# A change to a kernel

A Trainium2 kernel in Tile. Each change is traced through the code before it is run; then its result is given, and at the end why.

## The inputs

From the reference program:

~~~python
D_MODEL = 1024
BATCH = 1
SEQ = 1024
DEPTH = 1
CHUNK = 64
Q_BLOCK = 128
GDN_HEADS = D_MODEL // 256
GDN_DK = 128
GDN_DV = 128
GDN_WIDTH = GDN_HEADS * GDN_DV
FOX_HEADS = D_MODEL // 128
FOX_DH = 64
FOX_WIDTH = FOX_HEADS * FOX_DH
CONV_W = 4
D_FF = 4 * D_MODEL
D_PLE = 256
LN_EPS = 1e-5
NORM_EPS = 1e-6
ALPHA = (2.0 * DEPTH) ** 0.25
BETA_INIT = (8.0 * DEPTH) ** -0.25
GDN_QK = GDN_HEADS * GDN_DK
GDN_QKV = 2 * GDN_QK + GDN_WIDTH
OFF_Z = GDN_QKV
OFF_BETA = OFF_Z + GDN_WIDTH
OFF_A = OFF_BETA + GDN_HEADS
OFF_FOX = OFF_A + GDN_HEADS
OFF_F = OFF_FOX + 3 * FOX_WIDTH
D_IN = OFF_F + FOX_HEADS
kernel_name = 'hybrid_gdn_fox_deepnorm_block'
_first_inputs = setup_inputs
_narrow_inputs = setup_inputs
~~~

The reference program's inputs, by name, type and shape:

~~~text
x: float32 [1, 1024, 1024]
p: float32 [1, 1, 1024, 256]
ln_in_g: float32 [1024]
ln_in_b: float32 [1024]
w_in: float32 [1, 1024, 3600]
conv_w: float32 [1, 4, 1536]
a_log: float32 [1, 4]
dt_bias: float32 [1, 4]
gdn_norm_g: float32 [1, 128]
b_f: float32 [1, 8]
fox_norm_g: float32 [1, 64]
w_out: float32 [1, 1024, 1024]
ln1_g: float32 [1, 1024]
ln1_b: float32 [1, 1024]
w_up: float32 [1, 1024, 4096]
w_down: float32 [1, 4096, 1024]
w_ple: float32 [1, 256, 1024]
w_ple_gate: float32 [1, 1024, 1024]
b_ple_gate: float32 [1, 1024]
ln2_g: float32 [1, 1024]
ln2_b: float32 [1, 1024]
~~~

## The kernel

This version passes the check below. Parts that the changes do not touch are left out, as marked.

~~~python
from contextlib import ExitStack
import concourse.bass as bass
import concourse.tile as tile
from concourse import mybir
from concourse.masks import make_identity
from concourse._compat import with_exitstack
F32 = mybir.dt.float32
F32R = mybir.dt.float32r
BF16 = mybir.dt.bfloat16
I32 = mybir.dt.int32
AF = mybir.ActivationFunctionType
ALU = mybir.AluOpType
P = 128
T = 1024
D = 1024
NT = T // P
NK = D // P
GH = 4
FH = 8
DH = 64
# ... lines 21 to 24 left out
LN_EPS = 1e-5
NORM_EPS = 1e-6
BIG = 1.0e30
def _sl(i, n=P):
    return slice(i * n, (i + 1) * n)
@with_exitstack
def tile_block(ctx: ExitStack, tc: tile.TileContext, x, p, ln_in_g, ln_in_b, w_in, conv_w, a_log, dt_bias,
# ... lines 32 to 34 left out
    PS = bass.MemoryType.PSUM
    x, p, out = x[0], p[0, 0], out[0]
    w_in, conv_w, a_log, dt_bias = w_in[0], conv_w[0], a_log[0], dt_bias[0]
    w_out, w_up, w_down, w_ple, w_ple_gate = w_out[0], w_up[0], w_down[0], w_ple[0], w_ple_gate[0]
    def tt(eng, o, a, b, op):
        eng.tensor_tensor(out=o, in0=a, in1=b, op=op)
    def stt(o, a, s, b, op0, op1):
        nc.vector.scalar_tensor_tensor(out=o, in0=a, scalar=s, in1=b, op0=op0, op1=op1)
    def split_lo(eng, lo, src, hi):
        eng.tensor_tensor(out=lo, in0=src, in1=hi.bitcast(F32), op=ALU.subtract)
    cpool = ctx.enter_context(tc.tile_pool(name="const", bufs=1))
    spool = ctx.enter_context(tc.tile_pool(name="small", bufs=2))
    ast = ExitStack()
    apool = ast.enter_context(tc.tile_pool(name="act", bufs=1, reuse_waits="tile"))
    def rsqrt(y, v):
        n = v.shape[-1]
        a = spool.tile([P, 64], F32, tag="nwt", name="nwt")[:, :n]
        nc.vector.tensor_scalar(out=y.bitcast(I32), in0=v.bitcast(I32), scalar1=1, scalar2=None,
                                op0=ALU.logical_shift_right)
        nc.vector.tensor_scalar(out=y.bitcast(I32), in0=y.bitcast(I32), scalar1=-1.0,
                                scalar2=float(0x5F3759DF), op0=ALU.mult, op1=ALU.add)
        if n == 1:
            nc.vector.tensor_scalar(out=a, in0=v, scalar1=-0.5, scalar2=None, op0=ALU.mult)
            b = spool.tile([P, 1], F32, tag="nwb", name="nwb")
            for _ in range(3):
                stt(b, y, y, a, ALU.mult, ALU.mult)
                stt(y, b, 1.5, y, ALU.add, ALU.mult)
            return
        for _ in range(3):
            tt(nc.vector, a, y, y, ALU.mult)
            stt(a, a, -0.5, v, ALU.mult, ALU.mult)
            stt(y, a, 1.5, y, ALU.add, ALU.mult)
# ... lines 67 to 80 left out
        act_hi.append(apool.tile([P, 4, NK, P], F32R, tag=f"act_hi{n}", name=f"act_hi{n}"))
        act_lo.append(apool.tile([P, 4, NK, P], F32R, tag=f"act_lo{n}", name=f"act_lo{n}"))
# ... lines 83 to 107 left out
    wst = ExitStack()
    wpool = wst.enter_context(tc.tile_pool(name="wstream", bufs=2, reuse_waits="tile"))
    def ln_stats(xt, i=None, st=None):
        if st is None:
            st = spool.tile([P, 2, 6], F32, tag="st", name="st")
        for i in range(2) if i is None else (i,):
            nc.vector.bn_stats(out=st[:, i, :], in_=xt[:, _sl(i, 512)])
        return st
    def ln_rows(xt, g_b, b_b, o, how="dve", st=None):
        st = ln_stats(xt) if st is None else st
        mv = spool.tile([P, 2], F32, tag="mv", name="mv")
        nc.vector.bn_aggr(out=mv, in_=st)
        ve = spool.tile([P, 2], F32, tag="ve", name="ve")
        nc.vector.tensor_scalar(out=ve[:, 0:1], in0=mv[:, 1:2], scalar1=LN_EPS, scalar2=None, op0=ALU.add)
        rsqrt(ve[:, 1:2], ve[:, 0:1])
        if how == "dve":
            stt(o, xt, mv[:, 0:1], g_b, ALU.subtract, ALU.mult)
            for i in range(2):
                cs = _sl(i, 512)
                stt(o[:, cs], o[:, cs], ve[:, 1:2], b_b[:, cs], ALU.mult, ALU.add)
        else:
            stt(ve[:, 0:1], mv[:, 0:1], -1.0, ve[:, 1:2], ALU.mult, ALU.mult)
            nc.scalar.activation(out=o, in_=xt, func=AF.Identity, scale=ve[:, 1:2], bias=ve[:, 0:1])
            tt(nc.vector if how == "spread" else nc.gpsimd, o, o, g_b, ALU.mult)
            tt(nc.gpsimd, o, o, b_b, ALU.add)
    def to_act(src, t):
        for half in range(2):
# ... lines 135 to 137 left out
            hi = act_hi[t // 4][:, t % 4, half * 4:half * 4 + 4]
            nc.scalar.copy(out=hi, in_=ps)
            split_lo(nc.vector, act_lo[t // 4][:, t % 4, half * 4:half * 4 + 4], ps, hi)
    pdst = ExitStack()
    psd = pdst.enter_context(tc.tile_pool(name="psd", bufs=3, space=PS))
    pxs = ExitStack()
    psx = pxs.enter_context(tc.tile_pool(name="psa", bufs=5, space=PS, reuse_waits="tile"))
    def pj(name):
        return psd.tile([P, 512], F32, tag="pj", name=name)
    def sm(name):
        return psx.tile([P, 512], F32, tag="sm", name=name)
    def load_w(src, name):
        raw = wpool.tile([P, NK, P], F32, tag="w_raw", name=name + "_raw")
        nc.sync.dma_start(out=raw, in_=src.rearrange("(k q) c -> q k c", q=P))
        wh = wpool.tile([P, NK, P], F32R, tag="w_hi", name=name + "_hi")
        wl = wpool.tile([P, NK, P], F32R, tag="w_lo", name=name + "_lo")
        nc.scalar.copy(out=wh, in_=raw)
        split_lo(nc.gpsimd, wl, raw, wh)
        return wh, wl
    def w_split(src, name, eng):
        raw = wpool.tile([P, NK, P], F32, tag="w_raw", name=name + "_raw").rearrange("q a b -> q (a b)")
        nc.sync.dma_start(out=raw, in_=src)
        wh = wpool.tile([P, NK, P], F32R, tag="w_hi", name=name + "_hi").rearrange("q a b -> q (a b)")
        wl = wpool.tile([P, NK, P], F32R, tag="w_lo", name=name + "_lo").rearrange("q a b -> q (a b)")
        nc.scalar.copy(out=wh, in_=raw)
# ... lines 163 to 176 left out
    with tc.tile_pool(name="start", bufs=2, reuse_waits="tile") as stp:
# ... lines 178 to 205 left out
        def load_wv(k0):
            for k in range(k0, k0 + 4):
                raw = stp.tile([P, 520], F32, tag="wv_raw", name=f"wvr{k}", bufs=4)
# ... lines 209 to 217 left out
        def ple_prep(half):
            for k in range(2):
# ... lines 220 to 222 left out
                hi = pth[:, k, _sl(half, 512)]
# ... lines 224 to 270 left out
        ps = sm("ps_cols")
# ... lines 272 to 276 left out
    def col_stage(kp):
# ... lines 278 to 313 left out
        ps = sm("ps_cum")
        nc.tensor.matmul(ps[:, 0:96], upper, lgf, start=True, stop=True)
        nc.tensor.matmul(ps[:, 128:224], ones, lgf, start=True, stop=True)
        rows = kp.tile([P, P], F32, tag="rows", name="rows", bufs=1)
# ... lines 318 to 329 left out
        rv = rows[:, 32:96].rearrange("q (h t) -> q h t", t=8)
# ... lines 331 to 333 left out
        rt = kp.tile([P, P], F32, tag="rt", name="rt", bufs=1)
        nc.vector.tensor_copy(out=rt, in_=ps2[:, 0:P])
        nc.sync.dma_start(out=row_spill, in_=rt)
    with tc.tile_pool(name="colst", bufs=1, side="right") as kp:
        col_stage(kp)
    pxs.close()
    cst = ExitStack()
    cp = cst.enter_context(tc.tile_pool(name="conv", bufs=2, reuse_waits="tile"))
    def conv_silu(col, ti):
        edge = spool.tile([P, 3], F32, tag="edge", name="edge")
        for n, ps in proj_ch(col, f"g{ti}"):
            o = cp.tile([P, 512], F32, tag="cv", name="cv", bufs=3)
# ... lines 346 to 353 left out
            th = cp.tile([P, 512], F32, tag="th", name="th", bufs=3)
# ... lines 355 to 361 left out
    def fox_proj(pr):
        for w in range(2):
            for n, ps in proj_ch(2056 + w * 512 + pr * P, f"f{'qk'[w]}{pr}"):
                st = cp.tile([P, 512], F32, tag="cv", name="fst", bufs=3)
# ... lines 366 to 371 left out
        for n, ps in proj_ch(1536 + h * P, f"gz{h}"):
            sz = cp.tile([P, 512], F32, tag="cv", name="sz", bufs=3)
# ... lines 374 to 379 left out
    gst = ExitStack()
    gp = gst.enter_context(tc.tile_pool(name="gdn", bufs=2, reuse_waits="tile"))
    gr = gst.enter_context(tc.tile_pool(name="gdnr", bufs=2, side="right", reuse_waits="tile"))
    psx = pxs.enter_context(tc.tile_pool(name="psg", bufs=5, space=PS, reuse_waits="tile"))
# ... lines 384 to 391 left out
    def gdn_a(hp):
# ... lines 393 to 398 left out
        for h in hs:
            c = H[h]
            c["ka"] = gr.tile([P, 3, 8, P], F32, tag="ka", name=f"ka{h}", bufs=2)
# ... lines 402 to 421 left out
                        nc.tensor.transpose(ps[:, i], c["ka"][:, w, half * 4 + i], ident)
# ... lines 423 to 427 left out
        rr = gr.tile([P, 32], F32, tag="rr", name=f"rr{hp}")
# ... lines 429 to 444 left out
                    nc.tensor.matmul(ps[:, i], c["ka"][:, 0, ch], c["ka"][:, 0:2, ch], start=True, stop=True)
# ... lines 446 to 484 left out
    def gdn_b(hp):
        hs = (2 * hp, 2 * hp + 1)
        for lvl in range(2):
            for half in range(2):
# ... lines 489 to 498 left out
                for h in hs:
                    c, pm = H[h], pms[h]
                    tm, ttm = c["tm"], c["ttm"]
                    if lvl == 0:
                        ps1 = sm("ps_tp").rearrange("q (c i) -> q c i", i=P)
                        for i in range(4):
                            nc.tensor.matmul(ps1[:, i], ttm[:, half * 4 + i], pm[:, i], start=True, stop=True)
                    ps2 = sm("ps_ttp").rearrange("q (c i) -> q c i", i=P)
                    for i in range(4):
                        nc.tensor.matmul(ps2[:, i], pm[:, i], ttm[:, half * 4 + i], start=True, stop=True)
                    if lvl == 0:
                        tt(nc.vector, tm[:, cs], tm[:, cs], ps1, ALU.subtract)
                    tt(nc.vector, ttm[:, cs], ttm[:, cs], ps2, ALU.subtract)
    def gdn_chain(hp):
# ... lines 513 to 516 left out
        for ch in range(8):
            if ch:
                for h in hs:
                    c = H[h]
                    ps = sm("ps_ks")
                    nc.tensor.matmul(ps[:, 0:P], c["ka"][:, 0, ch], S[h], start=True, stop=True)
                    stt(c["vb"][:, ch], ps[:, 0:P], neg[:, h * 8 + ch:h * 8 + ch + 1], c["vb"][:, ch], ALU.mult, ALU.add)
            for h in hs:
                c = H[h]
                ps = sm("ps_vn")
# ... lines 527 to 529 left out
            if ch:
                for h in hs:
                    pss[h] = sm("ps_o")
                    nc.tensor.matmul(pss[h][:, 0:P], H[h]["qd"][:, ch], S[h], start=True, stop=False)
            if ch < 7:
                for h in hs:
                    c = H[h]
                    ps = sm("ps_s")
# ... lines 538 to 540 left out
                    else:
                        stt(S[h], S[h], egl[:, h * 8 + ch:h * 8 + ch + 1], ps[:, 0:P], ALU.mult, ALU.add)
            for h in hs:
                c = H[h]
                ps = sm("ps_o") if ch == 0 else pss[h]
                nc.tensor.matmul(ps[:, 0:P], c["ka"][:, 2, ch], vn[h], start=(ch == 0), stop=True)
                nc.scalar.activation(out=c["vb"][:, ch], in_=ps[:, 0:P], func=AF.Copy, scale=c["rq"][:, ch:ch + 1])
# ... lines 548 to 557 left out
        rsqrt(ro, ssf)
        for j, h in enumerate(hs):
            vb = H[h]["vb"]
            for half in range(2):
                cs = slice(half * 4, half * 4 + 4)
                tt(nc.vector if half else nc.gpsimd, vb[:, cs], vb[:, cs],
                   ro[:, 8 * j + half * 4:8 * j + half * 4 + 4].unsqueeze(2).to_broadcast([P, 4, P]), ALU.mult)
# ... lines 565 to 584 left out
    gst.close()
    pxs.close()
    fst = ExitStack()
    fp = fst.enter_context(tc.tile_pool(name="fox", bufs=2, reuse_waits="tile"))
    fh = [fst.enter_context(tc.tile_pool(name=f"foxh{j}", bufs=1, reuse_waits="tile")) for j in range(2)]
    fvp = fst.enter_context(tc.tile_pool(name="foxv", bufs=2, reuse_waits="tile"))
    frs = ExitStack()
    fr = frs.enter_context(tc.tile_pool(name="foxr", bufs=2, side="right", reuse_waits="tile"))
    psf = pxs.enter_context(tc.tile_pool(name="psf", bufs=2, space=PS, reuse_waits="tile"))
    def fox_load(h):
        pr, j = h // 2, h % 2
        raw = [fp.tile([P, T], F32, tag="qk_raw", name=f"qkr{h}_{w}", bufs=2) for w in range(2)]
        for w in range(2):
            for half in range(2):
                nc.sync.dma_start(out=raw[w][_sl(half, 64)], in_=qk_spill[w, pr, _sl(j, 64), :])
        qa = fh[j].tile([P, T], F32R, tag="qa", name=f"qa{h}")
        ka = fh[j].tile([P, T], F32R, tag="ka", name=f"ka{h}")
        kl = fh[j].tile([P, T], F32R, tag="kl", name=f"kl{h}")
        nc.scalar.copy(out=qa, in_=raw[0])
        split_lo(nc.vector, qa[64:128], raw[0][64:128], qa[64:128])
        nc.gpsimd.tensor_copy(out=ka, in_=raw[1])
        split_lo(nc.gpsimd, kl, raw[1], ka)
        cb = fh[j].tile([P, T], F32, tag="cb", name=f"cb{h}")
        nc.sync.dma_start(out=cb, in_=row_spill[32 + h * 8:40 + h * 8, :].rearrange("c i -> (c i)").partition_broadcast(P))
        return qa, ka, kl, cb
    def fox_values(pr):
        raw = fp.tile([P, 8, 2, DH], F32, tag="qk_raw", name=f"vr{pr}", bufs=2)
        nc.sync.dma_start(out=raw.rearrange("q t a d -> q t (a d)"),
                          in_=v_spill[:, _sl(pr)].rearrange("(t q) c -> q t c", q=P))
        va = []
        for j in range(2):
            va.append(fvp.tile([P, 8, 2, DH], F32R, tag="va", name=f"va{pr}_{j}", bufs=3))
            nc.scalar.copy(out=va[j][:, :, 0], in_=raw[:, :, j])
            split_lo(nc.gpsimd, va[j][:, :, 1], raw[:, :, j], va[j][:, :, 0])
        return va
    heads, pairs, tiles = {}, {}, {}
    def fox_a(h, r):
        j = h % 2
        qa, ka, kl, cb = heads[h]
        W = (r + 1) * P
        s = tiles[h, r] = fr.tile([P, T], F32, tag="s", name="s", bufs=2)
        m = fr.tile([P, 2], F32, tag="m", name="m", bufs=4)
        cut = min(W, 512) if W != 640 else 384
        for i, (n0, n1) in enumerate([(0, max(cut, 256)), (cut, W)][:1 + (W > 512)]):
            e = min(W, n1)
            diag = n0 <= r * P < n1
            ps = psf.tile([P, 512], F32, tag="sc", name="ps_sc")
            nc.tensor.matmul(ps[:, :n1 - n0], qa[:, _sl(r)], ka[:, n0:n1], start=True, stop=False)
            nc.tensor.matmul(ps[:, :n1 - n0], qa[:, _sl(r)], kl[:, n0:n1], start=False, stop=not diag)
            if diag:
                nc.tensor.matmul(ps[:, r * P - n0:(r + 1) * P - n0], identb, mask_f, start=False, stop=True)
            nc.vector.tensor_tensor_reduce(out=s[:, n0:e], in0=ps[:, :e - n0], in1=cb[:, n0:e], scale=1.0,
                                           scalar=3.0e38 if i == 0 else m[:, 0:1],
                                           op0=ALU.add, op1=ALU.min, accum_out=m[:, i:i + 1])
        nc.scalar.activation(out=s[:, :W], in_=s[:, :W], func=AF.Exp, bias=m[:, i:i + 1], scale=-1.0,
                             accum_out=pairs[h // 2][2][:, r, j:j + 1])
    def fox_b(h, r):
        g, rr = r // 2, r % 2
        nk = 2 * g + 2
        s = tiles.pop((h, r))
        if rr == 0:
            kmax = 4 if g < 2 else 8
            pool = fvp if kmax == 4 else fr
            pth = pool.tile([P, kmax, 2, P], F32R, tag=f"pt_hi{kmax}", name=f"pth{h}_{g}", bufs=1)
            ptl = pool.tile([P, kmax, 2, P], F32R, tag=f"pt_lo{kmax}", name=f"ptl{h}_{g}", bufs=1)
# ... lines 650 to 653 left out
        for k0 in range(0, r + 1, 4):
            kn = min(4, r + 1 - k0)
            pt = psf.tile([P, 512], F32, tag="pt", name="ps_pt").rearrange("q (c i) -> q c i", i=P)
            for i in range(kn):
                nc.tensor.transpose(pt[:, i], s[:, _sl(k0 + i)], ident)
            hi = pth[:, k0:k0 + kn, rr]
            nc.scalar.copy(out=hi, in_=pt[:, :kn])
            split_lo(nc.vector, ptl[:, k0:k0 + kn, rr], pt[:, :kn], hi)
    def fox_c(h, g):
        j = h % 2
        nk = 2 * g + 2
        va, osb, _ = pairs[h // 2]
        pth, ptl = tiles.pop((h, "c", g))
        po = psf.tile([P, 512], F32, tag="av", name="ps_av", bufs=1)
        for kb in range(nk):
            for i, pt in enumerate((pth, ptl)):
                nc.tensor.matmul(po[:, 0:256], va[j][:, kb].rearrange("q a d -> q (a d)"),
# ... lines 671 to 673 left out
        nc.scalar.copy(out=ot, in_=po[:, 0:256])
# ... lines 675 to 679 left out
    def fox_pair(pr):
        _, osb, ls = pairs[pr]
# ... lines 682 to 693 left out
        rsqrt(fn, ss)
        tt(nc.vector, fn, fn, lsf, ALU.mult)
        tt(nc.gpsimd, o16, o16, fn.unsqueeze(2).to_broadcast([P, 16, DH]), ALU.mult)
    def fox_out(pr):
        osb = pairs[pr][1]
        for half in range(2):
# ... lines 700 to 703 left out
            hi = act_hi[half][:, :, 4 + pr]
            nc.scalar.activation(out=hi, in_=ps, func=AF.Copy, scale=fox_g)
            stt(act_lo[half][:, :, 4 + pr], ps, fox_g, hi.bitcast(F32), ALU.mult, ALU.subtract)
# ... lines 707 to 711 left out
    def gdn_mix(h):
        o = fp.tile([P, 8, P], F32, tag="qk_raw", name=f"o{h}", bufs=2)
        nc.sync.dma_start(out=o.rearrange("q c i -> q (c i)"), in_=o_spill[h])
        for half in range(2):
            s = cp.tile([P, 512], F32, tag="cv", name="szl", bufs=3)
# ... lines 717 to 720 left out
            stt(s, ps, gdn_gh, s, ALU.mult, ALU.mult)
            hi = act_hi[half][:, :, h]
            s = s.rearrange("q (t i) -> q t i", i=P)
            nc.scalar.copy(out=hi, in_=s)
            split_lo(nc.gpsimd, act_lo[half][:, :, h], s, hi)
# ... lines 726 to 731 left out
    for i in range(n + 12):
# ... lines 733 to 738 left out
                gdn_mix((h - 6) * 2 + r // 4)
        if 1 <= i <= n:
            h, r = steps[i - 1]
            fox_b(h, r)
            if r % 2:
                tiles[h, "c", r // 2] = tiles.pop((h, "p"))
        if 2 <= i < n + 2:
            h, r = steps[i - 2]
            if r % 2:
                fox_c(h, r // 2)
                if r == 7 and h % 2:
                    fox_pair(h // 2)
                    later[max(i + 8, n - 14 + 4 * (h // 2))] = h // 2
        if i in later:
            fox_out(later[i])
    frs.close()
    pxs.close()
    h1_spill = tc.dram_tile([T, D], F32, name="h1_spill")
    acc_spill = tc.dram_tile([T, D], F32, name="acc_spill")
# ... lines 758 to 769 stand in the diff
    def w_tiles(name):
        places = [(wpool, t, 2) for t in ("w_hi", "w_lo") * 2]
        places += [(fh[0], t, 1) for t in ("qa", "ka", "kl", "cb")]
        places += [(fp, "qk_raw", 2)] * 2 + [(fh[1], t, 1) for t in ("qa", "ka", "kl", "cb")] + [(fvp, "va", 3)] * 2
        keys = [(n, k2, part) for n in range(2) for k2 in range(4) for part in range(2)]
        return {key: pool.tile([P, 2, 512], F32R, tag=tag, name=f"{name}_{i}", bufs=bufs)
                for i, (key, (pool, tag, bufs)) in enumerate(zip(keys, places))}
    def load_half(w, n, tiles, name):
        out = []
        for k2 in range(NK // 2):
            raw = wpool.tile([P, NK, P], F32, tag="w_raw", name=name + "_raw").rearrange("q a b -> q (a b)")
            raw = raw.rearrange("q (k c) -> q k c", c=512)
            nc.sync.dma_start(out=raw, in_=w[_sl(k2, 256), _sl(n, 512)].rearrange("(k q) c -> q k c", q=P))
            hi, lo = tiles[n, k2, 0], tiles[n, k2, 1]
            nc.scalar.copy(out=hi, in_=raw)
            split_lo(nc.gpsimd, lo, raw, hi)
            out += [(hi[:, i], lo[:, i]) for i in range(2)]
        return out
    def tok_mm(ps, t, ws):
        for k in range(NK):
# ... lines 790 to 802 stand in the diff
    g1 = fvp.tile([P, D], F32, tag="pt_hi4", name="g1", bufs=1)
# ... lines 804 to 809 stand in the diff
        j = t % 4
        if t >= 4:
            b11 = cp.tile([P, 512], F32, tag="cv", name="b11", bufs=3)
            nc.sync.dma_start(out=b11, in_=h1_spill[_sl(j), 0:512])
        for n in range(2):
# ... lines 815 to 928 stand in the diff
            stt(vj, vj, 1.0, pl, ALU.add, ALU.mult)
            nc.scalar.mul(out=hb, in_=hb, mul=ALPHA)
# ... lines 931 to 960 stand in the diff
        prod(h, "P3", pb)
# ... lines 962 to 1008 stand in the diff
            stt(v, v, 0.0, v, ALU.max, ALU.mult)
# ... lines 1010 to 1029 stand in the diff
    with tc.high_priority(offset=2 * LOOK):
        load_up(0)
    for c in range(NP):
# ... lines 1033 to 1050 stand in the diff
            return
# ... lines 1052 to 1063 stand in the diff
    R = {}
# ... lines 1065 to 1074 stand in the diff
            g = i * NP + c
            if c % 2 == 0:
                load_wd()
# ... lines 1078 to 1085 stand in the diff
                                     stop=(c == NP - 1 and wi == 2), skip_group_check=chain)
            if more:
                more(c)
# ... lines 1089 to 1101 stand in the diff
        tt(nc.gpsimd, W["B12", c], W["B12", c], W["B11", c], ALU.subtract)
        tt(nc.gpsimd, W["B22", c], W["B22", c], W["B12", c], ALU.subtract)
    done = [0]
    def t12_next(c):
        while ("B12", done[0]) in W and done[0] < NP and (done[0] // 2 < loaded[0] - 25 or c == NP - 1):
            t12(done[0])
            done[0] += 1
    def t34(c):
        tt(nc.gpsimd, W["B11", c], W["B22", c], W["B11", c], ALU.subtract)
        tt(nc.gpsimd, W["B21", c], W["B21", c], W["B22", c], ALU.subtract)
# ... lines 1112 to 1127 stand in the diff
        load_r(1)
        load_wd()
        load_r(2)
    down(0, b, False, "B22")
    down(1, a, False, "B11", with_acc)
    add(a, 0, 0)
    down(2, b, False, "B21", t12_next)
    add(b, 0, 0)
    down(3, a, True, "B22", t34)
    add(a, 0, 1)
    down(4, b, False, "B12")
# ... lines 1139 to 1146 stand in the diff
    add(a, 1, 0)
    for t in range(4):
        finish(t, "shared")
    for js in ((0, 1), (2,), (3,)):
# ... lines 1151 to 1160 stand in the diff
                        nc.tensor.matmul(b[j], rs[x][:, i, _sl(j - js[0])], Q[c0 + i][y],
                                         start=(c0 == 0 and i == 0 and wi == 0),
# ... lines 1163 to 1173 stand in the diff
def kernel(**inputs):
    import numpy as np
    import concourse.bacc as bacc
    from concourse.bass_utils import run_bass_kernel_spmd
    nc = bacc.Bacc("TRN2", target_bir_lowering=False, num_devices=1)
    arrays, args = {}, []
    for name in _INS:
        a = np.ascontiguousarray(inputs[name])
        arrays[f"in_{name}_dram"] = a
        args.append(nc.dram_tensor(f"in_{name}_dram", a.shape, mybir.dt.from_np(a.dtype), kind="ExternalInput").ap())
    for i, (shape, dtype) in enumerate(_OUTS):
        args.append(nc.dram_tensor(f"out_{i}_dram", shape, mybir.dt.from_np(np.dtype(dtype)), kind="ExternalOutput").ap())
    with tile.TileContext(nc) as tc:
        tile_block(tc, *args)
    r = run_bass_kernel_spmd(nc, [arrays], core_ids=[0])
    return r.results[0]["out_0_dram"]
~~~

## The check

Each version is built for the chip and then run in the instruction-level simulator with its race detector on. The run must end, and the outputs must be finite and agree with the reference within bounds. A version can fail by a data race, a semaphore race, a deadlock, NaN or inf, wrong values, a read of memory that it has not written, or a refusal by the build. The simulator fills memory that was never written with NaN and refuses most reads of bytes that still belong to an earlier tile. Tile gives a tile its slot at its first write; tiles of one tag take their slots in the order in which the code first writes them, while other ready work may be reordered; a deadlock over slots is found when the kernel is built.

## Change 1, to the kernel above

~~~diff
--- before.py
+++ after.py
@@ -758,12 +758,20 @@
     t2_spill = tc.dram_tile([512, 512], F32, name="t2_spill")
     sst = ExitStack()
     sbp = sst.enter_context(tc.tile_pool(name="sb", bufs=1, side="right", reuse_waits="tile"))
-    B = {}
-    def block(pool, name, tag=None):
-        b = pool.tile([P, 2, 4, 512], F32R, tag=tag or name, name=name)
-        B[name] = b[:, 0], b[:, 1]
-    block(sbp, "B11")
-    block(sbp, "B21")
+    B, BT = {}, {}
+    def block(name, *parts):
+        if len(parts) == 1:
+            (pool, tag), = parts
+            b = pool.tile([P, 2, 4, 512], F32R, tag=tag, name=name, bufs=1)
+            BT[name] = [(0, 4, b[:, 0], b[:, 1])]
+        elif len(parts) == 2:
+            BT[name] = [(0, 4, *(pool.tile([P, 4, 512], F32R, tag=tag, name=name, bufs=1) for pool, tag in parts))]
+        else:
+            b = [pool.tile([P, 2, 512], F32R, tag=tag, name=name, bufs=bufs) for pool, tag, bufs in parts]
+            BT[name] = [(0, 2, b[0], b[2]), (2, 4, b[1], b[3])]
+        B[name] = [[t[2 + i][:, k - t[0]] for t in BT[name] for k in range(t[0], t[1])] for i in range(2)]
+    block("B11", (sbp, "B11h"), (sbp, "B11l"))
+    block("B21", (sbp, "B21"))
     hst = ExitStack()
     hpool = hst.enter_context(tc.tile_pool(name="hrows", bufs=2, side="right", reuse_waits="tile"))
     psx = pxs.enter_context(tc.tile_pool(name="pso", bufs=5, space=PS, reuse_waits="tile"))
@@ -790,13 +798,13 @@
             for wi, (a, w) in enumerate(((act_hi, ws[k][0]), (act_hi, ws[k][1]), (act_lo, ws[k][0]))):
                 nc.tensor.matmul(ps, a[t // 4][:, t % 4, k], w, start=(k == 0 and wi == 0),
                                  stop=(k == NK - 1 and wi == 2))
-    def to_block(pool, name, j, row):
-        ps = pool.tile([P, 512], F32, tag="sm", name="ps_tr").rearrange("q (k i) -> q k i", i=P)
+    def to_block(bank, name, j, row):
+        ps = bank("ps_tr").rearrange("q (k i) -> q k i", i=P)
         for k in range(4):
             nc.tensor.transpose(ps[:, k], row[:, _sl(k)], ident)
-        hi, lo = (b[:, :, _sl(j)] for b in B[name])
-        nc.scalar.copy(out=hi, in_=ps)
-        split_lo(nc.vector, lo, ps, hi)
+        for k0, k1, hi, lo in BT[name]:
+            nc.scalar.copy(out=hi[:, :, _sl(j)], in_=ps[:, k0:k1])
+            split_lo(nc.vector, lo[:, :, _sl(j)], ps[:, k0:k1], hi[:, :, _sl(j)])
     wot = w_tiles("wo")
     with tc.high_priority(offset=LOOK):
         wo = [load_half(w_out, n, wot, f"wo{n}") for n in range(2)]
@@ -804,6 +812,10 @@
     b1 = fvp.tile([P, D], F32, tag="pt_lo4", name="b1", bufs=1)
     nc.scalar.dma_start(out=g1, in_=ln1_g[0].partition_broadcast(P))
     nc.scalar.dma_start(out=b1, in_=ln1_b[0].partition_broadcast(P))
+    rows = {}
+    def mix_blocks(t):
+        for name, row in rows.pop(t, ()):
+            to_block(sm, name, t % 4, row)
     for t in range(NT):
         h1 = hpool.tile([P, D], F32, tag="h1", name=f"h1_{t}")
         nc.sync.dma_start(out=h1, in_=h_spill[_sl(t), :])
@@ -815,114 +827,91 @@
             ps = pj("ps_mix")
             tok_mm(ps, t, wo[n])
             stt(h1[:, _sl(n, 512)], h1[:, _sl(n, 512)], ALPHA, ps, ALU.mult, ALU.add)
+        mix_blocks(t - 1)
         ln_rows(h1, g1, b1, h1)
         nc.sync.dma_start(out=h1_spill[_sl(t), :], in_=h1)
         if t < 4:
-            to_block(psx, "B11", j, h1[:, 0:512])
-            to_block(psx, "B21", j, h1[:, 512:D])
+            rows[t] = ("B11", h1[:, 0:512]), ("B21", h1[:, 512:D])
             continue
         if t == 4:
-            block(apool, "T2", "act_hi0")
-            block(apool, "T1", "act_lo0")
+            block("T2", (apool, "act_hi0"))
+            block("T1", (apool, "act_lo0"))
         t1 = cp.tile([P, 512], F32, tag="th", name="t1", bufs=3)
         t2 = cp.tile([P, 512], F32, tag="th", name="t2", bufs=3)
         tt(nc.gpsimd, t1, h1[:, 0:512], b11, ALU.subtract)
         tt(nc.gpsimd, t2, h1[:, 512:D], t1, ALU.subtract)
         nc.sync.dma_start(out=t2_spill[_sl(j), :], in_=t2)
-        to_block(psx, "T2", j, t2)
-        to_block(psx, "T1", j, t1)
-    hst.close()
-    fst.close()
-    cst.close()
-    wst.close()
-    pxs.close()
-    pdst.close()
+        rows[t] = ("T2", t2), ("T1", t1)
     PAIR = {"P1": ("A11", "B11"), "P2": ("A12", "B21"), "P6": ("S2", "T2"), "P5": ("S1", "T1"), "P7": ("S3", "T3"),
             "P3": ("S4", "B22"), "P4": ("A22", "T4")}
-    block(apool, "T3", "act_hi1")
-    block(apool, "B22", "act_lo1")
-    stp = sst.enter_context(tc.tile_pool(name="st", bufs=1, side="right", reuse_waits="tile"))
-    block(stp, "T4")
+    block("T3", (apool, "act_hi1"))
+    block("B22", (apool, "act_lo1"))
+    block("T4", (hpool, "h1", 2), (hpool, "h1", 2), (fh[1], "qa", 1), (fh[1], "ka", 1))
+    SLOT = {"raw": (wpool, "w_raw", 2), "hi": (wpool, "w_hi", 2), "lo": (wpool, "w_lo", 2), "qk": (fp, "qk_raw", 2),
+            "va": (fvp, "va", 3), "ph": (fvp, "pt_hi4", 1), "pl": (fvp, "pt_lo4", 1)}
+    SLOT.update({f"{tag}{j}": (fh[j], tag, 1) for j in range(2) for tag in ("qa", "ka", "kl", "cb")})
+    def slot(key, shape, name, dt=F32):
+        pool, tag, bufs = SLOT[key]
+        return pool.tile(shape, dt, tag=tag, name=name, bufs=bufs)
     def combos(eng, a, s):
         tt(eng, s["S3"], a["A11"], a["A21"], ALU.subtract)
         tt(eng, s["S1"], a["A21"], a["A22"], ALU.add)
         tt(eng, s["S2"], a["A22"], s["S3"], ALU.subtract)
         tt(eng, s["S4"], a["A12"], s["S2"], ALU.subtract)
-    class Places:
-        def __init__(self, pool, tags):
-            self.pool, self.tags = pool, {tag: (shape, dt, bufs) for tag, shape, dt, bufs in tags}
-            self.first = {tag: self.new(tag, tag) for tag in self.tags}
-        def new(self, tag, name):
-            shape, dt, bufs = self.tags[tag]
-            return self.pool.tile(shape, dt, tag=tag, name=name, bufs=bufs)
-        def __call__(self, tag, name=None):
-            return self.first.pop(tag) if tag in self.first else self.new(tag, name or tag)
-    gst = ExitStack()
-    gps = gst.enter_context(tc.tile_pool(name="gps", bufs=1, space=PS, reuse_waits="tile"))
-    gq = gst.enter_context(tc.tile_pool(name="gate", bufs=1, reuse_waits="tile"))
     wb = [P, 4, 256]
+    GA = [{}, {}]
+    GSLOT = {("A11", 0): "raw", ("A12", 0): "raw", ("A21", 0): "kl0", ("A22", 0): "cb0",
+             ("A11", 1): "qa0", ("A12", 1): "ka0", ("A21", 1): "va", ("A22", 1): "va"}
+    def load_g(nm, h):
+        k, n = int(nm[2]) - 1, int(nm[1]) - 1
+        a = GA[h][nm] = slot(GSLOT[nm, h], wb, f"g{nm}_{h}")
+        nc.sync.dma_start(out=a, in_=w_ple_gate[k * 512:k * 512 + 512, n * 512 + h * 256:n * 512 + h * 256 + 256]
+                          .rearrange("(k q) c -> q k c", q=P))
     with tc.high_priority(offset=LOOK):
-        G = Places(gq, [("A11_0", wb, F32, 1), ("A12_0", wb, F32, 1), ("ghi", wb, F32R, 2), ("glo", wb, F32R, 2),
-                        ("A21_0", wb, F32, 1), ("A22_0", wb, F32, 1), ("gS2", wb, F32, 1),
-                        ("r0", [P, D], F32, 2), ("rb", [P, 512], F32, 2), ("rt", [P, 512], F32, 2),
-                        ("A11_1", wb, F32, 1), ("A12_1", wb, F32, 1), ("A21_1", wb, F32, 1), ("A22_1", wb, F32, 1),
-                        ("bg", [P, D], F32, 1), ("gv", wb, F32, 2), ("pl", [P, 2, 256], F32, 2),
-                        ("hb", [P, 2, 256], F32, 2)])
-        GP = Places(gps, [("sm", [P, 512], F32, 2), ("a0", wb, F32, 1), ("a1", wb, F32, 1), ("b", wb, F32, 1)])
-        GA = [{}, {}]
-        def load_g(nm, h):
-            k, n = int(nm[2]) - 1, int(nm[1]) - 1
-            a = GA[h][nm] = G(f"{nm}_{h}")
-            nc.sync.dma_start(out=a, in_=w_ple_gate[k * 512:k * 512 + 512, n * 512 + h * 256:n * 512 + h * 256 + 256]
-                              .rearrange("(k q) c -> q k c", q=P))
-        bg = G("bg")
         for h in range(2):
             load_g("A11", h)
             load_g("A12", h)
             if h == 0:
                 load_g("A21", 0)
                 load_g("A22", 0)
-                nc.scalar.dma_start(out=bg, in_=b_ple_gate[0].partition_broadcast(P))
         load_g("A21", 1)
         load_g("A22", 1)
-    gps2 = GP
-    class Rot:
-        @staticmethod
-        def tile(shape, dt, tag, name):
-            return GP("sm", name)
+        bg = slot("va", [P, D], "bg")
+        nc.scalar.dma_start(out=bg, in_=b_ple_gate[0].partition_broadcast(P))
     def gate_mm(ps, a, b, first):
         for j in range(4):
             for k in range(4):
                 for wi, (s, w) in enumerate(((0, 0), (0, 1), (1, 0))):
-                    nc.tensor.matmul(ps[:, j], B[b][s][:, k, _sl(j)], a[w][:, k],
+                    nc.tensor.matmul(ps[j // 2][:, j % 2], B[b][s][k][:, _sl(j)], a[w][:, k],
                                      start=(first and j % 2 == 0 and k == 0 and wi == 0),
                                      stop=(j % 2 == 1 and k == 3 and wi == 2), skip_group_check=True)
     gs = [{}, {}]
     def prod(h, p, ps=None):
         s, t = PAIR[p]
         src = GA[h][s]
-        hi, lo = G("ghi", f"g{s}h"), G("glo", f"g{s}l")
+        hi, lo = slot("hi", wb, f"g{s}h", F32R), slot("lo", wb, f"g{s}l", F32R)
         nc.scalar.copy(out=hi, in_=src)
         split_lo(nc.vector, lo, src, hi)
         first = ps is None
         if first:
-            ps = GP(f"a{h}" if p == "P1" else "b", f"ps_g{p}")
+            ps = [bank(f"ps_g{p}").rearrange("q (j c) -> q j c", c=256) for bank in ((sm, sm) if p == "P1" else (sm, pj))]
         gate_mm(ps, (hi, lo), t, first)
         return ps
-    def bias(n, h):
-        return bg[:, n * 512 + h * 256:n * 512 + h * 256 + 256].unsqueeze(1).to_broadcast(wb)
-    def vals(p, n, h):
-        v = G("gv")
-        tt(nc.vector, v, p, bias(n, h), ALU.add)
+    def vals(key, p, n, h):
+        v = slot(key, wb, "gv")
+        bias = bg[:, n * 512 + h * 256:n * 512 + h * 256 + 256].unsqueeze(1).to_broadcast([P, 2, 256])
+        for jj in range(2):
+            tt(nc.vector, v[:, 2 * jj:2 * jj + 2], p[jj], bias, ALU.add)
         return v
     def plus(v, p):
-        tt(nc.vector, v, v, p, ALU.add)
+        for jj in range(2):
+            tt(nc.vector, v[:, 2 * jj:2 * jj + 2], v[:, 2 * jj:2 * jj + 2], p[jj], ALU.add)
     def gout(v, n, h, t0):
         cs = slice(n * 512 + h * 256, n * 512 + h * 256 + 256)
         nc.scalar.activation(out=v, in_=v, func=AF.Tanh, scale=0.5)
         for jj in range(2):
             rows = slice(t0 * 512 + jj * 256, t0 * 512 + jj * 256 + 256)
-            pl, hb = G("pl"), G("hb")
+            pl, hb = (cp.tile([P, 2, 256], F32, tag=tag, name=name, bufs=3) for tag, name in (("cv", "pl"), ("th", "hb")))
             nc.sync.dma_start(out=pl, in_=ple_spill[rows, cs].rearrange("(j q) c -> q j c", q=P))
             nc.sync.dma_start(out=hb, in_=h1_spill[rows, cs].rearrange("(j q) c -> q j c", q=P))
             vj = v[:, 2 * jj:2 * jj + 2]
@@ -931,30 +920,31 @@
             tt(nc.gpsimd, vj, vj, hb, ALU.add)
             nc.sync.dma_start(out=acc_spill[rows, cs].rearrange("(j q) c -> q j c", q=P), in_=vj)
     def rest(j):
-        r0, rb, rt = G("r0"), G("rb"), G("rt")
+        r0, r2 = slot("qk", [P, D], "r0"), slot("cb1", [P, 2, 512], "r2")
+        rb, rt = r2[:, 0], r2[:, 1]
         nc.sync.dma_start(out=r0, in_=h1_spill[_sl(j), :])
         nc.sync.dma_start(out=rb, in_=h1_spill[_sl(4 + j), 512:D])
         nc.sync.dma_start(out=rt, in_=t2_spill[_sl(j), :])
         tt(nc.gpsimd, r0[:, 0:512], rt, r0[:, 0:512], ALU.subtract)
         tt(nc.gpsimd, r0[:, 512:D], r0[:, 512:D], rt, ALU.subtract)
-        to_block(Rot, "T3", j, r0[:, 0:512])
-        to_block(Rot, "B22", j, rb)
-        to_block(Rot, "T4", j, r0[:, 512:D])
+        to_block(pj, "T3", j, r0[:, 0:512])
+        to_block(pj, "B22", j, rb)
+        to_block(pj, "T4", j, r0[:, 512:D])
     def gate_start(h):
         gs[h]["a"] = prod(h, "P1")
-        x = vals(gs[h]["a"], 0, h)
+        x = vals("pl" if h else "ph", gs[h]["a"], 0, h)
         plus(x, prod(h, "P2"))
         gout(x, 0, h, 0)
         a = GA[h]
         a["S3"], a["S1"], a["S4"] = a["A11"], a["A21"], a["A12"]
     def gate_end(h):
         ps, a = gs[h]["a"], GA[h]
-        a["S2"] = G("gS2", f"gS2_{h}")
+        a["S2"] = slot("kl1", wb, f"gS2_{h}")
         combos(nc.vector, dict(a), a)
         prod(h, "P6", ps)
-        y = vals(ps, 0, h)
+        y = vals("ph", ps, 0, h)
         pb = prod(h, "P5")
-        z = vals(pb, 1, h)
+        z = vals("pl", pb, 1, h)
         prod(h, "P7", ps)
         plus(z, ps)
         gout(z, 1, h, 1)
@@ -962,47 +952,48 @@
         plus(y, pb)
         gout(y, 0, h, 1)
         prod(h, "P4", ps)
-        gout(vals(ps, 1, h), 1, h, 0)
+        gout(vals("pl", ps, 1, h), 1, h, 0)
     gate_start(0)
     gate_start(1)
     for j in range(4):
         rest(j)
     gate_end(0)
     gate_end(1)
-    gst.close()
     NP = DFF // 256
-    ust = ExitStack()
-    ups = ust.enter_context(tc.tile_pool(name="ups", bufs=8, space=PS, reuse_waits="tile"))
-    up = ust.enter_context(tc.tile_pool(name="up", bufs=2, reuse_waits="tile"))
     wt, row = [P, 4, P], [P, 512]
-    U = Places(up, [("uraw", [P, NK, 2, P], F32, 2), ("u11", row, F32, 2), ("u12", row, F32, 2), ("uhi", wt, F32R, 5),
-                    ("ulo", wt, F32R, 5)] + [("w" + s, wt, F32, 1) for s in ("S3", "S1", "S2", "S4")] +
-               [("u22", row, F32, 2), ("u21", row, F32, 2)] + [("d" + s, row, F32, 2) for s in ("S3", "S1", "S2", "S4")])
+    HL = ("kl0", "cb0", "qk", "qk", "cb1")
+    hl = [0]
     r_spill = {(nm, c): tc.dram_tile([4, P, 512], F32, name=f"r{nm}_{c}")
                for c in range(NP // 4) for nm in ("A11", "A12", "A22", "S3", "S1", "S2", "S4")}
     uraw = {}
     def load_up(c):
-        uraw[c] = U("uraw", f"uraw{c}")
-        nc.sync.dma_start(out=uraw[c], in_=w_up[:, _sl(c, 256)].rearrange("(k q) (f c) -> q k f c", q=P, c=P))
+        uraw[c] = []
+        for f in range(2):
+            v = slot("raw" if c % 2 == 0 else ("qa0", "ka0")[f], [P, NK, P], f"uraw{c}_{f}")
+            nc.sync.dma_start(out=v, in_=w_up[:, (2 * c + f) * P:(2 * c + f + 1) * P].rearrange("(k q) c -> q k c", q=P))
+            uraw[c].append(v)
     def mlp_up(c):
         raw = uraw.pop(c)
-        a = {"A11": raw[:, 0:4, 0], "A12": raw[:, 4:8, 0], "A21": raw[:, 0:4, 1], "A22": raw[:, 4:8, 1]}
-        for nm in ("S3", "S1", "S2", "S4"):
-            a[nm] = U("w" + nm)
+        a = {f"A{f + 1}{k + 1}": raw[f][:, 4 * k:4 * k + 4] for f in range(2) for k in range(2)}
+        s31, s24 = slot("kl1", [P, 2, 4, P], "wS31"), slot("va", [P, 2, 4, P], "wS24")
+        a.update({"S3": s31[:, 0], "S1": s31[:, 1], "S2": s24[:, 0], "S4": s24[:, 1]})
+        ua, ub = (slot(key, [P, 2, 512], name) for key, name in (("hi", "ua"), ("lo", "ub")))
+        da, db = (slot("va", [P, 2, 512], name) for name in ("da", "db"))
         ps = {}
         def prod(p, chain=None):
             s, t = PAIR[p]
-            hi, lo = U("uhi", f"u{s}h"), U("ulo", f"u{s}l")
+            v = slot(HL[hl[0] % 5], [P, 2, 4, P], f"u{s}", F32R)
+            hl[0] += 1
+            hi, lo = v[:, 0], v[:, 1]
             nc.scalar.copy(out=hi, in_=a[s])
             split_lo(nc.vector, lo, a[s], hi)
-            ps[p] = ps[chain] if chain else ups.tile([P, 512], F32, tag="up", name=f"ps_u{p}")
+            ps[p] = ps[chain] if chain else (pj if p == "P2" else sm)(f"ps_u{p}")
             for k in range(4):
                 for wi, (w, b) in enumerate(((hi, 0), (hi, 1), (lo, 0))):
-                    nc.tensor.matmul(ps[p], w[:, k], B[t][b][:, k], start=(chain is None and k == 0 and wi == 0),
+                    nc.tensor.matmul(ps[p], w[:, k], B[t][b][k], start=(chain is None and k == 0 and wi == 0),
                                      stop=(k == 3 and wi == 2), skip_group_check=chain is not None)
             return ps[p]
-        def keep(tag, p):
-            v = U(tag)
+        def keep(v, p):
             nc.scalar.copy(out=v, in_=p)
             return v
         def act(v):
@@ -1010,20 +1001,19 @@
         p1 = prod("P1")
         p2 = prod("P2")
         combos(nc.vector, a, a)
-        u11 = keep("u11", p1)
+        u11 = keep(ua[:, 0], p1)
         tt(nc.vector, u11, u11, p2, ALU.add)
         act(u11)
-        u12 = keep("u12", prod("P6", "P1"))
-        u22 = keep("u22", prod("P5"))
+        u12 = keep(ua[:, 1], prod("P6", "P1"))
+        u22 = keep(ub[:, 0], prod("P5"))
         tt(nc.vector, u22, u22, prod("P7", "P1"), ALU.add)
         act(u22)
         tt(nc.vector, u12, u12, prod("P3", "P5"), ALU.add)
         act(u12)
-        u21 = keep("u21", prod("P4", "P1"))
+        u21 = keep(ub[:, 1], prod("P4", "P1"))
         act(u21)
         d = {"A11": u11, "A12": u21, "A21": u12, "A22": u22}
-        for nm in ("S3", "S1", "S2", "S4"):
-            d[nm] = U("d" + nm)
+        d.update({"S3": da[:, 0], "S1": da[:, 1], "S2": db[:, 0], "S4": db[:, 1]})
         combos(nc.gpsimd, d, d)
         for nm in ("A11", "A12", "A22", "S3", "S1", "S2", "S4"):
             nc.sync.dma_start(out=r_spill[nm, c // 4][c % 4], in_=d[nm])
@@ -1033,18 +1023,23 @@
         if c + 1 < NP:
             load_up(c + 1)
         mlp_up(c)
-    ust.close()
-    ast.close()
-    sst.close()
-    dps = ctx.enter_context(tc.tile_pool(name="dps", bufs=1, space=PS, reuse_waits="tile"))
-    dq = ctx.enter_context(tc.tile_pool(name="dq", bufs=4, side="right", reuse_waits="tile"))
-    wd = ctx.enter_context(tc.tile_pool(name="wd", bufs=1, reuse_waits="tile"))
-    acp = ctx.enter_context(tc.tile_pool(name="accp", bufs=1, reuse_waits="tile"))
-    W = {}
+    W, W2 = {}, {}
     ORDER = ("P3", "P1", "P2", "P6", "P5", "P7")
     WORDER = ("B22", "B11", "B21", "B12")
     w_down_v = w_down.rearrange("(c f q) n -> f q c n", f=2, q=P)
     loaded = [0]
+    PL = {"B22": ["ph", "pl"] + [("act_hi0", i) for i in range(4)] + [("act_lo0", i) for i in (0, 1)],
+          "B11": [(f"act_{x}1", i) for x in ("hi", "lo") for i in range(4)],
+          "B21": ["va", "va", "va", "kl0", "cb0", "kl1", "qk", "qk"],
+          "B12": [("act_lo0", 2), ("act_lo0", 3), "cb1", "qa0", "ka0", "raw", "raw", "qa1"]}
+    ACC = ("lo", "lo", "hi", "hi", "ka1")
+    big = {}
+    def wd_tile(key, name, dt=F32):
+        if isinstance(key, str):
+            return slot(key, [P, 2, 512], name, dt)
+        if (key[0], dt) not in big:
+            big[key[0], dt] = apool.tile([P, 4, 2, 512], dt, tag=key[0], name=name, bufs=1)
+        return big[key[0], dt][:, key[1]]
     def load_wd():
         i = loaded[0]
         if i >= 32:
@@ -1052,12 +1047,19 @@
         loaded[0] += 1
         nm, c = WORDER[i // 8], 2 * (i % 8)
         f, n = int(nm[1]) - 1, int(nm[2]) - 1
-        w2 = wd.tile([P, 2, 512], F32, tag=f"{nm}_{c // 2}", name=f"{nm}_{c}")
+        w2 = wd_tile(PL[nm][c // 2], f"{nm}_{c}")
+        W2[nm, c] = w2
         W[nm, c], W[nm, c + 1] = w2[:, 0], w2[:, 1]
         nc.sync.dma_start(out=w2, in_=w_down_v[f, :, c:c + 2, _sl(n, 512)])
-    def split_r(tag, src, eng):
-        hi, lo = (dq.tile(row, F32R, tag=tag + s, name=tag + s) for s in "hl")
-        hi, lo = (v.rearrange("q (a b) -> q a b", b=src.shape[-1]) if len(src.shape) == 3 else v for v in (hi, lo))
+    x0 = sbp.tile([P, 4, 512], F32, tag="B11h", name="rr", bufs=1)
+    x1 = sbp.tile([P, 4, 512], F32R, tag="B11l", name="rh", bufs=1)
+    x2 = sbp.tile([P, 2, 4, 512], F32R, tag="B21", name="rl", bufs=1)
+    x3 = [hpool.tile([P, 2, 512], F32R, tag="h1", name="ql", bufs=2) for _ in range(2)]
+    count = {"r": 0, "q": 0}
+    def split_d(which, src, eng):
+        i = count[which] % 4
+        count[which] += 1
+        hi, lo = (x1[:, i], x2[:, 0, i]) if which == "r" else (x2[:, 1, i], x3[i // 2][:, i % 2])
         nc.scalar.copy(out=hi, in_=src)
         split_lo(eng, lo, src, hi)
         return hi, lo
@@ -1065,10 +1067,10 @@
     def load_r(g):
         if g < len(ORDER) * NP:
             p, c = ORDER[g // NP], g % NP
-            R[g] = dq.tile(row, F32, tag="rr", name="rr")
+            R[g] = x0[:, g % 4]
             nc.sync.dma_start(out=R[g], in_=r_spill[PAIR[p][0], c // 4][c % 4])
-    banks = [[dps.tile(row, F32, tag=f"{s}{j}", name=f"ps_d{s}") for j in range(4)] for s in "ba"]
-    b, a = banks
+    b = [bank("ps_db") for bank in (pj, pj, pj, sm)]
+    a = [sm("ps_da") for _ in range(4)]
     AHEAD = 3
     def down(i, ps, chain, nm, more=None):
         for c in range(NP):
@@ -1078,8 +1080,8 @@
                 if c // 2 % 3 == 2 - i % 3:
                     load_wd()
             load_r(g + AHEAD)
-            rs = split_r("r", R.pop(g), nc.vector)
-            qs = split_r("q", W[nm, c], nc.vector)
+            rs = split_d("r", R.pop(g), nc.vector)
+            qs = split_d("q", W[nm, c], nc.vector)
             for wi, (x, y) in enumerate(((0, 0), (0, 1), (1, 0))):
                 for j in range(4):
                     nc.tensor.matmul(ps[j], rs[x][:, _sl(j)], qs[y], start=(not chain and c == 0 and wi == 0),
@@ -1089,13 +1091,18 @@
     acc = {}
     def add(ps, t0, n):
         for j in range(4):
-            v = acc[t0 * 4 + j][:, _sl(n, 512)]
+            v = acc[t0 * 4 + j][n]
             tt(nc.vector, v, v, ps[j], ALU.add)
     def with_acc(c):
         if c % 2 == 0:
             t = c // 2
-            acc[t] = acp.tile([P, D], F32, name=f"acc{t}")
-            nc.sync.dma_start(out=acc[t], in_=acc_spill[_sl(t), :])
+            if t < 5:
+                v = slot(ACC[t], [P, 2, 512], f"acc{t}")
+                acc[t] = [v[:, n] for n in range(2)]
+            else:
+                acc[t] = [cp.tile(row, F32, tag=("cv", "th")[n], name=f"acc{t}_{n}", bufs=3) for n in range(2)]
+            for n in range(2):
+                nc.sync.dma_start(out=acc[t][n], in_=acc_spill[_sl(t), _sl(n, 512)])
         if c == 10:
             add(b, 0, 1)
     def t12(c):
@@ -1112,16 +1119,34 @@
     Q = {}
     def q4(c):
         if c % 2 == 0:
-            hi = wd.tile([P, 2, 512], F32R, tag=f"B22_{c // 2}", name=f"q4h_{c}")
-            lo = wd.tile([P, 2, 512], F32R, tag=f"B12_{c // 2}", name=f"q4l_{c}")
+            q2 = [wd_tile(PL[nm][c // 2], f"q4_{c}", F32R) for nm in ("B22", "B12")]
             for i in range(2):
-                Q[c + i] = hi[:, i], lo[:, i]
+                Q[c + i] = [v[:, i] for v in q2]
         nc.scalar.copy(out=Q[c][0], in_=W["B21", c])
         split_lo(nc.gpsimd, Q[c][1], W["B21", c], Q[c][0])
     def finish(t, how, st=None):
-        ln_rows(acc[t], g2, b2, acc[t], how, st)
+        v = acc[t]
+        if st is None:
+            st = spool.tile([P, 2, 6], F32, tag="st", name="st")
+            for n in range(2):
+                nc.vector.bn_stats(out=st[:, n, :], in_=v[n])
+        mv = spool.tile([P, 2], F32, tag="mv", name="mv")
+        nc.vector.bn_aggr(out=mv, in_=st)
+        ve = spool.tile([P, 2], F32, tag="ve", name="ve")
+        nc.vector.tensor_scalar(out=ve[:, 0:1], in0=mv[:, 1:2], scalar1=LN_EPS, scalar2=None, op0=ALU.add)
+        rsqrt(ve[:, 1:2], ve[:, 0:1])
+        if how != "dve":
+            stt(ve[:, 0:1], mv[:, 0:1], -1.0, ve[:, 1:2], ALU.mult, ALU.mult)
         for n in range(2):
-            nc.sync.dma_start(out=out[_sl(t), _sl(n, 512)], in_=acc[t][:, _sl(n, 512)])
+            g, b_ = (w[:, _sl(n, 512)] for w in (g2, b2))
+            if how == "dve":
+                stt(v[n], v[n], mv[:, 0:1], g, ALU.subtract, ALU.mult)
+                stt(v[n], v[n], ve[:, 1:2], b_, ALU.mult, ALU.add)
+            else:
+                nc.scalar.activation(out=v[n], in_=v[n], func=AF.Identity, scale=ve[:, 1:2], bias=ve[:, 0:1])
+                tt(nc.gpsimd, v[n], v[n], g, ALU.mult)
+                tt(nc.gpsimd, v[n], v[n], b_, ALU.add)
+            nc.sync.dma_start(out=out[_sl(t), _sl(n, 512)], in_=v[n])
     with tc.high_priority(offset=LOOK):
         load_wd()
         load_r(0)
@@ -1139,8 +1164,7 @@
     add(b, 0, 1)
     add(b, 1, 1)
     down(5, a, True, "B11", q4)
-    g2 = wd.tile([P, D], F32, tag="B21_0", name="g2")
-    b2 = wd.tile([P, D], F32, tag="B21_1", name="b2")
+    g2, b2 = (W2["B21", c].rearrange("q a b -> q (a b)") for c in (4, 6))
     nc.scalar.dma_start(out=g2, in_=ln2_g[0].partition_broadcast(P))
     nc.scalar.dma_start(out=b2, in_=ln2_b[0].partition_broadcast(P))
     add(a, 1, 1)
@@ -1151,10 +1175,11 @@
         w = P * len(js)
         m = 512 // w
         for c0 in range(0, NP, m):
-            r = dq.tile([P, m, w], F32, tag="rr", name="rr4")
-            nc.sync.dma_start(out=r, in_=r_spill["A22", c0 // 4][c0 % 4:c0 % 4 + m, :, js[0] * P:js[0] * P + w]
+            r = x0[:, count["r"] % 4]
+            rv = r.rearrange("q (c w) -> q c w", w=w)
+            nc.sync.dma_start(out=rv, in_=r_spill["A22", c0 // 4][c0 % 4:c0 % 4 + m, :, js[0] * P:js[0] * P + w]
                               .rearrange("c q w -> q c w"))
-            rs = split_r("r", r, nc.vector)
+            rs = [v.rearrange("q (c w) -> q c w", w=w) for v in split_d("r", r, nc.vector)]
             for i in range(m):
                 for wi, (x, y) in enumerate(((0, 0), (0, 1), (1, 0))):
                     for j in js:
@@ -1163,11 +1188,19 @@
                                          stop=(c0 + i == NP - 1 and wi == 2))
         for j in js:
             t = 4 + j
-            st = ln_stats(acc[t], 1)
-            v = acc[t][:, 0:512]
-            tt(nc.vector, v, v, b[j], ALU.add)
-            ln_stats(acc[t], 0, st)
+            st = spool.tile([P, 2, 6], F32, tag="st", name="st")
+            nc.vector.bn_stats(out=st[:, 1, :], in_=acc[t][1])
+            tt(nc.vector, acc[t][0], acc[t][0], b[j], ALU.add)
+            nc.vector.bn_stats(out=st[:, 0, :], in_=acc[t][0])
             finish(t, "dve" if j == 3 else "shared", st)
+    hst.close()
+    sst.close()
+    fst.close()
+    cst.close()
+    wst.close()
+    ast.close()
+    pxs.close()
+    pdst.close()
 _INS = ['x', 'p', 'ln_in_g', 'ln_in_b', 'w_in', 'conv_w', 'a_log', 'dt_bias', 'gdn_norm_g', 'b_f', 'fox_norm_g',
         'w_out', 'ln1_g', 'ln1_b', 'w_up', 'w_down', 'w_ple', 'w_ple_gate', 'b_ple_gate', 'ln2_g', 'ln2_b']
 _OUTS = [((1, T, D), 'float32')]
~~~

### Trace

1. Hunks in order.
 - `block`, `B`, `BT`: blocks made of one, two or four tiles. B11 is split over tags `B11h` and `B11l`; B21 is one tile.
 - `to_block` takes a bank function and loops over the parts in `BT`.
 - `rows` and `mix_blocks` are new: the transposes of row t move one iteration later.
 - The mix loop fills `rows[t]` instead of calling `to_block`. The pool closes after it are gone. T3, B22 and T4 go onto old tags. `slot` replaces `Places`. Gate PSUM comes from `sm` and `pj`.
 - `rest`, `gate_start` and `gate_end` use slots.
 - `load_up` and `mlp_up` use old tags.
 - The down phase puts W tiles on `PL`, acc 0 to 4 on `ACC` and the later ones on `cv` and `th`, and x0 to x3 on the B11, B21 and `h1` tags. `finish` is unrolled, and the pools close at the end.

2. Shapes and sizes. `SLOT` tags were `[P, NK, P]`, `[P, T]`, `[P, 8, 2, DH]` or `[P, 4, 2, P]`, each 4096 B per partition. The new tiles `[P, 4, 256]`, `[P, 2, 512]`, `[P, NK, P]` and `[P, D]` are also 4096 B. `act_hi0` was `[P, 4, NK, P]`, 16384 B, and `[P, 2, 4, 512]` is 16384 B. `pl` and `hb` are 2048 B on `cv` and `th`, which hold `[P, 512]`. No tag grows.

3. PSUM. `psd` has 3 banks and `psx`, reopened as `pso`, has 5, so 8 in all. Are there enough during the gate? The `a` pair of h=0 takes two `sm`, that of h=1 takes two, and each P2, P5 product takes one `sm` and one `pj`. That is 5 `sm` live at most. The h=1 P2 tile needs the slot freed by the h=0 P2, not the oldest slot; slots come from a free pool, so it is available once `plus(x, ...)` has read it. In the down phase `b` takes 3 `pj` and 1 `sm`, and `a` takes 4 `sm`: 3 and 5 exactly.

4. Accumulation flags in `gate_mm`. Bank `ps[j // 2]` holds j even in columns 0:256 and j odd in 256:512. `start` is set for j=0 and j=2 at k=0, wi=0, so each bank is cleared once. At j=1 the bits of its columns are clear, so its first write overwrites, as the Trainium skill's PSUM page describes for two groups in one bank. This closes.

5. The slots of the mix loop. `h1` has 2 buffers. At t=1 the row of t=0 is still needed by `mix_blocks(0)`, and h1_1 takes the second slot. h1_2 is written only at t=2, after `mix_blocks(0)` at t=1. `th` has 3 buffers: t1 and t2 of t=4 are live into t=5, but `mix_blocks(t - 1)` stands before the `t1`, `t2` writes of t=5, so they can be released first. No cycle.

6. Does every row reach its block? The rows by hand:
 - t=0: `rows.pop(-1, ())` gives nothing; later `rows[0] = ("B11", ...), ("B21", ...)`.
 - t=1: `mix_blocks(0)` writes B11 and B21 columns 0:128.
 - t=4: `mix_blocks(3)` writes columns 384:512 of B11 and B21, so those are complete. Then `block("T2", ...)`, `block("T1", ...)` and `rows[4] = ("T2", t2), ("T1", t1)`.
 - t=5: `mix_blocks(4)` writes T2 and T1 columns 0:128.
 - t=6: columns 128:256.
 - t=7: `mix_blocks(6)` writes columns 256:384, and the body ends with `rows[7] = ("T2", t2), ("T1", t1)`.
 The range is `NT` = 8, so there is no t=8.

7. Who calls `mix_blocks(7)`? After the loop the diff goes straight to `PAIR = {...}`, `block("T3", ...)`, `SLOT`, `slot`, `combos`, `load_g`, `gate_mm`, `prod`, `vals`, `plus`, `gout`. These lines are all printed, and none calls it. `rest(j)` calls `to_block` only for T3, B22 and T4. `gate_start` holds P1, P2 and `gout`. The `rows` inside `gout` is a local slice. The phase calls are `gate_start(0)`, `gate_start(1)`, `rest(0..3)`, `gate_end(0)`, `gate_end(1)`. The only call in the printed text is `mix_blocks(t - 1)`. So columns 384:512 of T2 and T1, high and low parts, are never written. The removed code called `to_block(psx, "T2", j, t2)` in the same iteration and had no such remainder.

8. Who reads those columns? `gate_end(0)` runs `prod(h, "P6", ps)` with `PAIR["P6"] = ("S2", "T2")`. In `gate_mm` at j=3 the stationary operand is `B["T2"][s][k][:, _sl(3)]`, columns 384:512 of T2. T2 lies on apool tag `act_hi0`, whose previous owner is the `act_hi0` activation tile. Those bytes were written under that tile and never under T2. P5 does the same with T1 on `act_lo0`, and `mlp_up` repeats both.

9. Can anything stop the version before that read? T2 takes its slot at t=5 in `mix_blocks(4)`; the last reads of `act_hi[0]` are those of `tok_mm` at t=3, so the slot is free. GA uses `raw` twice, `kl0`, `cb0`, `qa0`, `ka0` and `va` twice; `bg` is the third `va` of 3. All earlier holders are wo tiles, last read at t=7. `ph` and `pl` follow g1 and b1, last read in the t=7 `ln_rows`. T4 takes both `h1` slots, and with row 7 spilled nothing holds them. No slot waits on a later user.

10. Gate order: in `gate_end`, y sits on `ph` and z on `pl`; `gout(z, 1, h, 1)` comes before the last `vals("pl", ps, 1, h)`, so `pl` is freed in order.

11. The up phase: `load_up(0)` takes both `raw` slots after `gate_end(0)` has used A11 and A12 of h=0; `load_up(1)` takes `qa0` and `ka0` after `gate_end(1)`. Each `mlp_up` takes three `va` tiles (wS24, da, db). `HL` has five entries with `qk` twice, and each tile is read only by its own product. This closes.

12. The down phase: x0 to x3 reuse B11h, B11l, B21 and `h1` after the last `mlp_up`. `q4` creates F32R tiles on `act_hi0` and `act_lo0` in `down(5)`, after the B22 and B12 halves are last read in `down(3)` and `down(4)`, and B12's `t12` is past by then. g2 and b2 are views of W2 tiles for B21, written after `q4` reads them. Closing order at the end is last opened first on each side.

13. Weighing. The missing last row of T2 and T1 holds on every schedule: no instruction writes these columns. The first reader is the P6 matmul of `gate_end(0)` at j=3, which reads bytes that are still those of the old `act_hi0` tile. Nothing in the slots or banks is found to stop the build earlier. Wrong numbers could only follow if the read were allowed, and the simulator refuses such a read. The forecast is a read of another tile's bytes.

Verdict before the run: it reads memory that it has not written, or goes out of bounds (chance of passing: 3 in 100).

### Result

The version read memory that it had not written, or went out of bounds.

~~~text
RuntimeError: Attempt to read data for sbuf tensor T2_7110 (id: 865) accessed memory that's potentially conflicting with
  - act_hi0_81 (line 81, id: 11)
~~~

## Trying a fix

Step 7 found this fault. In the message T2_7110 is the tile read and act_hi0_81 the conflicting former owner of tag `act_hi0`, as step 8 predicts. The repair must supply `mix_blocks(NT - 1)` after the loop, before the gate; that also fills T1.

~~~diff
--- before.py
+++ after.py
@@ -843,4 +843,5 @@
         nc.sync.dma_start(out=t2_spill[_sl(j), :], in_=t2)
         rows[t] = ("T2", t2), ("T1", t1)
+    mix_blocks(NT - 1)
     PAIR = {"P1": ("A11", "B11"), "P2": ("A12", "B21"), "P6": ("S2", "T2"), "P5": ("S1", "T1"), "P7": ("S3", "T3"),
             "P3": ("S4", "B22"), "P4": ("A22", "T4")}
~~~

`rows[7]` is now popped, so columns 384:512 of T2 and T1 are written, high and low, before P6 and P5 read them. The call takes two `sm` banks in turn, each released after its split, and frees the last `t1` and `t2` before `hb` needs `th`. No space is added. The remaining risk is a later fault in the gate, up or down phases that the first stop hid, for instance over shared slots. Chance of passing: 84 in 100.

The patched version passed the check.

The pass confirms that draining row 7 cures the fault, on the simulator; the patched version was not run on a chip. The added line keeps every part of the change, with its slots and banks. No second fault showed behind the first.

## Why change 1 failed

The deciding rule comes from the check's text: most reads of bytes that still belong to an earlier tile are refused, and this matmul's read is one of them. Before the change these columns were protected because `to_block` ran for T2 and T1 in the same iteration that made `t2` and `t1`, so the loop left no remainder.

A chip would be harmed (not run): by the code, its matmuls would take stale activation values as T2 and T1, giving wrong gate and MLP results.

The trace in hindsight. Steps 6 to 8 decided it: the eight trips, the missing last call, and the P6 read at j = 3.

Step 9 is false in "All earlier holders are wo tiles". The `w_raw` slots last held staging tiles of `load_half`, named `wo0_raw` or `wo1_raw`, which are read only there and not at t=7. `w_tiles` gives only two of the three `va` buffers to wo, so the third's earlier holder is a fox value tile. Its conclusion that no slot blocks survives.

The patched version, which keeps the same slots, banks and closing order, settles the doubts of steps 3, 5 and 9 to 12 for the simulator. No step named a second fault.

To carry over. When a loop body's work is deferred by one iteration (`mix_blocks(t - 1)`), count the last trip and find what drains the final entry, a call after the loop or an extra trip, before the first reader of the data it writes.
